# A change to a kernel

A Trainium2 kernel in raw Bass. Each change is traced through the code before it is run; then its result is given, and at the end why.

## The inputs

From the reference program:

~~~python
D_MODEL = 1024
BATCH = 1
SEQ = 512
DEPTH = 2
N_MEM = 256
XA_HEADS = 4
XA_HD = D_MODEL // XA_HEADS
W_A = D_MODEL
H_A = 8
HD_A = W_A // H_A
CONV_A = 4
C_RG = 8.0
W_B = D_MODEL // 2
POOL_WINDOWS = (2, 4, 8, 16)
G_B = len(POOL_WINDOWS)
HD_B = W_B // G_B
IN_AB = 2 * W_A + W_B
OUT_AB = W_A + W_B
CONV_C = 31
D_FF = 3 * D_MODEL
CONV_F = 3
EPS = 1e-6
N_EVEN = (DEPTH + 1) // 2
N_ODD = DEPTH // 2
DEPTH_2 = 1
GRID_W = 64
HEAD_DIM = 64
RWKV_HEADS = 8
RWKV_WIDTH = RWKV_HEADS * HEAD_DIM
DECAY_RANK = 64
ICLR_RANK = 64
GATE_RANK = 128
NA_HEADS = 8
NA_WIDTH = NA_HEADS * HEAD_DIM
NA_MAX_WIN_ROWS = 8
NA_WIN_COLS = 16
N_GROUPS = 4
EXPERTS_PER_GROUP = 8
N_EXPERTS = N_GROUPS * EXPERTS_PER_GROUP
D_EXPERT = 256
TOP_K_IN_GROUP = 2
RMS_EPS = 1e-6
GN_EPS = 64e-5
NEG_INF = -1e30
RWKV_COLS = 3 * RWKV_WIDTH + 2 * DECAY_RANK + 2 * ICLR_RANK + GATE_RANK
NA_COLS = 3 * NA_WIDTH
GATE_COLS = 2 * D_MODEL
IN_COLS = RWKV_COLS + NA_COLS + GATE_COLS
def setup_inputs(seed=0):
    out = dict(first_inputs(seed))
    for name, value in second_inputs(seed + 1).items():
        if name != "x":
            out[name + "_2"] = value
    return out
def setup_inputs(seed=0):
    import zlib
    import numpy as np
    out = dict(_drawn_inputs(seed))
    spreads = {}
    factors = {'a_gate_x_b': 4.694,
     'a_gate_a_b': 8.0,
     'c_b_pw1': 3.386,
     'c_ln_b': 3.149,
     'xa_norm': 4.07,
     'xa_mem_norm': 2.908,
     'lnx_g_2': 2.937,
     'lnx_b_2': 6.447,
     'q_gain_2': 8.0,
     'k_gain_2': 8.0,
     'rpb_2': 7.654,
     'b_gate_2': 8.0,
     'b_router_group_2': 46.943,
     'b_router_expert_2': 3.135}
    for name, (base, spread) in spreads.items():
        noise = np.random.default_rng([zlib.crc32(name.encode()), seed]).standard_normal(out[name].shape)
        drawn = base * np.exp(spread * noise) if base else spread * noise
        out[name] = __import__('jax').numpy.asarray(drawn.astype(out[name].dtype))
    for name, factor in factors.items():
        out[name] = (out[name] * factor).astype(out[name].dtype)
    return out
~~~

## The kernel

This version passes the check below. Parts that the changes do not touch are left out, as marked.

~~~python
import itertools
import math
from contextlib import ExitStack
import numpy as np
import concourse.bass as bass
from concourse import mybir
F32 = mybir.dt.float32
F32R = mybir.dt.float32r
U8 = mybir.dt.uint8
U32 = mybir.dt.uint32
ALU = mybir.AluOpType
ACT = mybir.ActivationFunctionType
AX_X = mybir.AxisListType.X
P = 128
D = 1024
S = 512
# ... lines 17 to 28 left out
HEAD = 64
# ... lines 30 to 42 left out
LEVELS = 6
QUARTER = 32
C_GROUPS = 5
# ... lines 46 to 64 left out
    at, n = {}, 0
    for key, _, _ in _vector_names():
        at[key] = n
# ... lines 68 to 70 left out
        at[key] = n
        n += taps * width // P
    for key in ("q_gain", "k_gain"):
        at[key] = n
# ... lines 75 to 137 left out
def _conv_taps(w):
    p = np.arange(P)
    rows = np.zeros((P, KT, 4, C_GROUPS), np.float32)
# ... lines 141 to 144 left out
    same = (p[:, None] % QUARTER == np.arange(QUARTER)[None, :]).astype(np.float32)
# ... lines 146 to 155 left out
    at, n = {}, 0
    for k, v in arrays.items():
        at[k] = (n, v.shape[1])
        n += v.shape[1]
    return at, n
class Line:
    counting = True
    def __init__(self, sem, step=1):
        self.sem, self.step, self.count, self.value = sem, step, 0, {}
    def mark(self, *event):
        self.count += self.step
        assert self.value.get(event, self.count) == self.count, event
        self.value[event] = self.count
        return self.sem, self.step
    def at(self, *event):
        return self.sem, (self.value.get(event, self.step) if Line.counting else self.value[event])
# ... lines 172 to 174 left out
    def matmul(self, *args, **kw):
        return self
# ... lines 177 to 179 left out
    def then_inc(self, *args):
        return self
    def wait_ge(self, *args):
        return self
def build(nc, stream, vectors, consts, rconsts, x_in, mem_in, gates_w, group_w, lora_w,
# ... lines 185 to 187 left out
    def line(name, step=1):
        lines.append(Line(stack.enter_context(nc.semaphore(name)), step))
# ... lines 190 to 193 left out
    def sb(ctx, name, shape, dt=F32):
        one = ctx.enter_context(nc.sbuf_tensor(name, shape, dt))
        over = math.prod(shape[1:]) * (1 if dt == U8 else 4) % 64
        if 0 < over <= 32:
            ctx.enter_context(nc.sbuf_tensor(f"fill{next(fill)}", [P, 8], F32))
# ... lines 199 to 209 left out
    bank = [stack.enter_context(nc.psum_tensor(f"bank{i}", [P, S], F32)) for i in range(8)]
# ... lines 211 to 289 left out
    PREP_STEPS, DIR_STEPS, TAIL_STEPS, NEXT_AT = 8, 22, 5, 15
# ... lines 291 to 295 left out
        p_gain8 = sb(ph, "p_gain8", [P, 1])
    first_half.close()
    with ExitStack() as ph:
        rc_at, n_rc = _places(_rwkv_consts())
# ... lines 300 to 308 stand in the diff
        na_score = sb(ph, "na_score", [P, 4, S])
        na_pT = sb(ph, "na_pT", [P, 4, S])
        rw_tail = sb(ph, "rw_tail", [P, 2, S])
        na_bias = sb(ph, "na_bias", [P, 2, 10, GRID_W])
        na_out = sb(ph, "na_out", [P, S])
        na_stat = sb(ph, "na_stat", [P, 4, 64])
        for d in range(2):
            of_direction(d, "GA")
        for d in range(2):
            of_direction(d, "X", "LT")
        rw_rkv12 = []
        for part in range(2):
            for i in range(SLOTS):
                place_of = (i - mixers_at) % SLOTS, part
                if place_of in ((0, 1), (1, 0)):
                    rw_rkv12.append(sb(ph, f"rw_rkv{len(rw_rkv12) + 1}", [P, 3, S]))
                    of_direction(len(rw_rkv12) - 1, "U")
                else:
                    for names in {(0, 0): ("XT2",), (1, 1): ("UW",), (2, 0): ("MT2",), (2, 1): ("N", "S")}[place_of]:
# ... lines 328 to 341 stand in the diff
        rw_tokV2 = sb(ph, "rw_tok_V", [P, 2, 4, P])
        rw_up = sb(ph, "rw_lora_w", [P, 3, RW])
        rw_rkv0 = sb(ph, "rw_rkv0", [P, 3, S])
        rw_c = sb(ph, "rw_constants", [P, n_rc])
        rw_masks = sb(ph, "rw_level_masks", [P, 2 * LEVELS, HEAD], U8)
        na_qk = sb(ph, "na_qk", [P, 2, S])
        rw_omka = sb(ph, "rw_omka", [P, 4])
        for d in range(2):
            of_direction(d, "DC")
# ... lines 351 to 426 left out
    def take_bank(T, name, freed_by, *event):
        b = bank_turn[0] % 7
        assert bank_of.get(name, b) == b, name
        bank_turn[0] += 1
        if bank_freed[b]:
            T.wait_ge(*bank_freed[b][0].at(*bank_freed[b][1]))
        bank_freed[b] = (freed_by, event)
        bank_of[name] = b
        return bank[b]
    def held(*name):
        return bank[bank_of[name]]
# ... lines 438 to 453 left out
    def act_split(A, m):
# ... lines 455 to 457 left out
        A.activation(ring(m)["hi"][m % SLOTS][:, :], ring(m)["raw"][m % RAW][:, :], ACT.Copy).then_inc(*w_hi.mark(m))
# ... lines 459 to 468 left out
    def matmul(T, out_ap, lhsT, rhs, first=True, last=True):
        return T.matmul(out_ap, lhsT, rhs, start=first, stop=last, skip_group_check=True)
# ... lines 471 to 474 left out
    def project(T, n, cols, c, acts, tiles, b, done, event, ready=None, width=S, rest=None):
# ... lines 476 to 487 left out
        return V.scalar_tensor_tensor(out=out_ap, in0=in0, scalar=scalar, in1=in1, op0=op0, op1=op1)
    def ts(V, out_ap, a, s1, s2, op0, op1=None):
# ... lines 490 to 498 left out
    def act_norm_tile(A, i, j, x_ready, xg_free=None, square_free=None):
# ... lines 500 to 554 left out
    def pe_norm_sums(T, i):
# ... lines 556 to 560 left out
        matmul(T, bank[7][:, :], const("ones"), square[:, (KT - 1) % 2, :], False, True).then_inc(
            *pe_norm.mark(i, "sum"))
    def act_norm_root(A, i):
        A.wait_ge(*pe_norm.at(i, "sum"))
        A.activation(root[:, :], bank[7][:, :], ACT.Sqrt, scale=1.0 / D, bias=const("eps")).then_inc(
# ... lines 566 to 571 left out
    def pe_out(T, units, cols, acts, tiles, done, tag, i=None, ready=None, opened=None, after=None):
# ... lines 573 to 584 left out
    def act_out(A, units, cols, added, tag, i, xg_free, square_free, beside=None, after=None, taken=0):
# ... lines 586 to 597 left out
    def dve_out(V, units, cols, done, added, tag, i=None, bias=None, beside=None, after=None, taken=0):
# ... lines 599 to 615 left out
        if i is not None and i not in (6, 8):
# ... lines 617 to 742 left out
    def act_decay(A):
        A.wait_ge(*dve_ab.at("s"))
        A.activation(decay_e, decay_s, ACT.Exp, scale=-1.0).then_inc(*act_ab.mark("decay_exp"))
    def act_mixer(A):
# ... lines 747 to 762 left out
        def grouped(*gs):
            for g in gs:
                A.wait_ge(*dve_ab.at("grouped", g))
                A.activation(ab_y_hi[:, 4 + g, :], ab_tmp[g % 2][:, :], ACT.Copy).then_inc(*act_ab.mark("yb_hi", g))
        def multipliers(mine):
# ... lines 768 to 770 left out
            for h in mine:
                A.activation(ab_mult[h], ab_ga[:, h % 4, :], ACT.Tanh, scale=decay_pos[:, h:h + 1]).then_inc(
                    *act_ab.mark("tanh", h))
                A.activation(ab_ga[:, h % 4, :], ab_ga[:, h % 4, :], ACT.Exp, scale=decay_neg[:, h:h + 1]).then_inc(
# ... lines 775 to 1056 left out
    def pe_xa_stage(T, l):
# ... lines 1058 to 1064 left out
        def values(u):
# ... lines 1066 to 1068 left out
            for t in range(2):
                b = take_bank(T, (l, "v", u, t), dve_xa, l, "v", u, t)
                rows = slice(t * P, (t + 1) * P)
# ... lines 1072 to 1296 left out
    def sp_conformer(Y):
        Y.wait_ge(*pe_f.at(0, "x", 2, KT - 1))
        Y.dma_start(c_mem[:, :, :], mem_in).then_inc(*c_mem_load.mark("mem"))
        Y.dma_start(c_rows[:, :], conv_taps).then_inc(*c_rows_load.mark("rows"))
# ... lines 1301 to 1312 left out
    def pe_conformer(T):
# ... lines 1314 to 1319 left out
        def mean(j):
            T.wait_ge(*dve_c.at("h", j))
            matmul(T, bank[7][:, :], const("ones"), c_h[:, j, :], j == 0, j == KT - 1).then_inc(*pe_c.mark("mean", j))
# ... lines 1323 to 1350 left out
    def act_conformer(A):
# ... lines 1352 to 1371 left out
        A.activation(c_mu[:, :], bank[7][:, :], ACT.Copy, scale=1.0 / D).then_inc(*act_c.mark("mean"))
# ... lines 1373 to 1381 left out
        for j in range(KT):
# ... lines 1383 to 1385 left out
            A.activation(c_s_hi[:, j, :], c_h[:, j, :], ACT.Copy).then_inc(*act_c.mark("s_hi", j))
        act_out(A, units_of("pw2", 4), 2 * P, dve_c, ("x",), 4, pe_c.at("c2", KT - 1), None)
    def dve_conformer(V):
# ... lines 1389 to 1393 left out
        def weights(j):
            if j >= 2:
                V.wait_ge(*pe_c.at("conv", j - 2))
            else:
                V.wait_ge(*c_rows_load.at("rows"))
# ... lines 1399 to 1534 left out
    def pe_second(T, first):
# ... lines 1536 to 1544 left out
        for u in range(2):
# ... lines 1546 to 1548 left out
            for t in range(4):
                rows = slice(t * P, (t + 1) * P)
# ... lines 1551 to 1565 left out
        for m in range(2 * KT):
# ... lines 1567 to 1571 left out
            if m == FIRST_AT:
                T.wait_ge(*rw_const_load.at("up"))
# ... lines 1574 to 1576 left out
    def act_second(A, first):
        A.wait_ge(*x_spilled[0].at("x"))
        for s, (name, u, c, mu) in enumerate(p_shifts):
# ... lines 1580 to 1584 left out
            A.activation(shift_target(s), p_shift[:, s % 2, :], ACT.Copy, scale=p_mu0[:, mu:mu + 1]).then_inc(
# ... lines 1586 to 1619 left out
    def dve_second(V, first):
# ... lines 1621 to 1625 left out
        ts(V, p_gain8[:, :], vcol("q_gain"), HEAD ** -0.5, None, ALU.mult).then_inc(*dve_p.mark("gain8"))
# ... lines 1627 to 1670 left out
        for m in range(2 * KT):
# ... lines 1672 to 1680 left out
            if m == FIRST_AT:
                V.wait_ge(*rw_const_load.at("up"))
                V.tensor_copy(rw_masks[:, :, :].rearrange("p m c -> p (m c)"), rw_masks_f32).then_inc(
# ... lines 1684 to 1697 left out
    def side_by_side(quarter, tail, attention, first):
        heads, others, running, begun, step = [attention()], [], [(0, first)], 1, PREP_STEPS
        while heads or others or running:
            if begun < 4 and step == begun * NEXT_AT:
# ... lines 1702 to 1709 left out
            if step * 7 % 10 < 7:
                advance(heads)
            step += 1
    def steps(n):
        for step in range(n):
            yield
    def rconst(name):
        a, n = rc_at[name]
# ... lines 1718 to 1723 stand in the diff
        return ap.unsqueeze(1).to_broadcast([P, n, HEAD])
    def blocks(b, n):
        return b[:, 0:n * HEAD].rearrange("p (n c) -> p n c", c=HEAD)
    def fours(q):
        return slice(4 * q, 4 * q + 4)
    def quad(b):
        return b[:, :].rearrange("p (t c) -> p t c", t=4)
    def by_chunk(ap):
        return ap.rearrange("p (c t) -> p c t", t=CHUNK)
    def even_odd(ap):
        return ap.rearrange("p (i e) j -> p e i j", e=2)
    rw_masks_f32 = x[:, 3:5, :].rearrange("p a b -> p (a b)")[:, 0:2 * LEVELS * HEAD]
# ... lines 1736 to 1743 left out
    def wait_stored(E):
        for i in range(P_GATE + 2 * KT - STAGES, P_GATE + 2 * KT):
            E.wait_ge(*p_store[i % STAGES].at(i))
# ... lines 1747 to 1755 left out
    def sp_before_combine(Y):
        for d in range(2):
            Y.wait_ge(*pe_rw[d].at("UW", 3, 1))
# ... lines 1759 to 1769 left out
    def sp_first(Y):
# ... lines 1771 to 1773 left out
        Y.dma_start(rw_up[:, :, :], lora_w).then_inc(*rw_const_load.mark("up"))
# ... lines 1775 to 1780 left out
    def sp_mixers(Y):
# ... lines 1782 to 1795 left out
        def attention():
# ... lines 1797 to 1800 left out
            for t in range(4):
# ... lines 1802 to 1805 left out
                for half in range(2):
# ... lines 1807 to 1809 left out
                    for a in range(2):
                        for par in range(2):
                            at = 1 - a + 4 * (1 - half)
                            Y.dma_start(na_bias[a * HEAD:(a + 1) * HEAD, par, :, :],
                                        bias_na[2 * t + par, at:at + 10, :, :].rearrange("m q k -> q m k")).then_inc(
# ... lines 1815 to 1828 left out
        for step in range(PREP_STEPS):
            advance(first)
        side_by_side(quarter, tail, attention, first)
    def pe_parts(T):
        def quarter(t):
            return [key(t)] + [direction(t, d) for d in range(2)]
        def head_sums(T, b, squares):
            for i in range(4):
                mm = matmul(T, b[:, 2 * i:2 * i + 2], squares[:, i * P:(i + 1) * P], const("head_ones")[:, 0:P:HEAD])
            return mm
        def spread(T, b, columns):
            for i in range(4):
                for e in range(2):
                    mm = matmul(T, b[half_rows(e), i * P:(i + 1) * P],
                                columns[:, 2 * i + e:2 * i + e + 1].to_broadcast([P, HEAD]), const("ident"))
# ... lines 1844 to 1857 left out
            b = take_bank(T, ("kk_inv", t), dve_kk, "kk", t)
            T.wait_ge(*dve_kk.at("inv", t))
            mm = spread(T, b, kk_inv)
            mm.then_inc(*pe_kk.mark("inv", t))
# ... lines 1862 to 1869 stand in the diff
                b = take_bank(T, (name, t, d), by_act, name, t)
                matmul(T, b[:, :], rw_up[half_rows(d), m, t * P:(t + 1) * P], low[half_rows(d), :]).then_inc(
                    *done.mark(name, t))
            yield from steps(PREP_STEPS - 1 - d)
            b = take_bank(T, ("At", t, d), by_act, "At", t, 1)
            T.wait_ge(*by_dve.at("A", t))
# ... lines 1876 to 1881 stand in the diff
                    for q in range(2):
                        for e in range(2):
                            rows, c = half_rows(q ^ e), half_rows(2 * i + e)
                            mm = matmul(T, b[q][half_rows(e ^ cross), i * HEAD:(i + 1) * HEAD], lhs[rows, c],
                                        rhs[rows, c])
                        if i == 3:
                            mm.then_inc(*done.mark(name, t, q))
            def block_product(b, n, e, out_half, lhs, rhs):
# ... lines 1890 to 1900 stand in the diff
            for q in range(2):
                T.wait_ge(*by_dve.at("lak", t, q))
            for par in range(2):
                for i in range(4):
                    for e in range(2):
                        mm = matmul(T, b[half_rows(e), (4 * par + i) * HEAD:(4 * par + i + 1) * HEAD],
                                    one["U"][half_rows(e), block_at(par, e, i), :],
                                    rw_tokV[half_rows(e), i, par * HEAD:(par + 1) * HEAD])
            mm.then_inc(*done.mark("G", t))
# ... lines 1910 to 1916 stand in the diff
                    for e in range(2):
# ... lines 1918 to 1927 stand in the diff
                    T.wait_ge(*pool_rw[d].at(name, t))
                    for i in range(4):
                        mm = T.transpose(b[:, i * P:(i + 1) * P], src[:, i * P:(i + 1) * P], const("ident"))
                    mm.then_inc(*done.mark(name, t))
                T.wait_ge(*by_act.at("U", t, l))
                if l < LEVELS - 1:
                    b_x = take_bank(T, ("X", t, d, l), by_dve, "X", t, l)
                b = take_bank(T, ("XT", t, d, l), by_dve, "XT", t, l)
                for n in range(8):
                    for e in range(2):
                        if l < LEVELS - 1:
                            mx = block_product(b_x, n, e, 1 - e, XT, one["U"])
                        mm = block_product(b, n, e, e, one["U"], XT)
                if l < LEVELS - 1:
                    mx.then_inc(*done.mark("X", t, l))
                mm.then_inc(*done.mark("XT", t, l))
                yield
            T.wait_ge(*by_dve.at("XT", t, LEVELS - 1))
            T.wait_ge(*by_act.at("G", t))
            for par in range(2):
                b = take_bank(T, ("UW", t, d, par), by_act, "UW", t, par)
                for i in range(4):
                    for e in range(2):
                        mm = matmul(T, b[half_rows(e), i * P:(i + 1) * P], XT[half_rows(e), block_at(par, e, i), :],
                                    one["GA"][half_rows(e), par, i, :])
# ... lines 1953 to 1969 stand in the diff
                T.wait_ge(*(act_tail.at("y", t - 1) if t else act_norm.at(7, "root")))
            def y_within(q):
                T.wait_ge(*by_dve.at("Lrk", t, q))
# ... lines 1973 to 1991 stand in the diff
                b = take_bank(T, ("S", t, d, step), by_dve, "S", t, step)
                c = order[step]
                T.wait_ge(*by_dve.at("S", t, step - 1))
                for par in range(2):
                    hc = slice(par * HEAD, (par + 1) * HEAD)
# ... lines 1997 to 2003 stand in the diff
                for par in range(2):
                    hc = slice(par * HEAD, (par + 1) * HEAD)
                    o = slice(c * CHUNK, (c + 1) * CHUNK)
                    mm = matmul(T, bank[7][hc, o], one["S"][hc, c, :], R[hc, o], False, d == 1 and c == 7)
# ... lines 2008 to 2030 left out
        def attention():
            for u in range(8):
# ... lines 2033 to 2037 left out
                for i in na_order:
                    qt, hc = 2 * half + i % 2, half_rows(i // 2)
                    b = take_bank(T, ("na_s", u, i), dve_na, "score", u, i)
                    matmul(T, b[:, :], na_qk[hc, 0, qt * P:(qt + 1) * P], na_qk[hc, 1, :]).then_inc(
# ... lines 2042 to 2058 left out
                for k in range(4):
                    T.wait_ge(*act_na.at("pT", u, k))
                    for par in range(2):
                        hc = half_rows(par)
# ... lines 2063 to 2066 left out
    def act_parts(A):
        def quarter(t):
            return [key(t)] + [direction(t, d) for d in range(2)]
        def act_identities(t, d):
            one, done = rw[d], act_rw[d]
            A.activation(one["X"][:, :, :], repeated(rconst("ident2"), 8), ACT.Copy).then_inc(*done.mark("X", t))
            if t >= 2:
                A.wait_ge(*pe_rw[d].at("UW", t - 2, 1))
            A.activation(one["XT2"][:, t % 2], repeated(rconst("ident2"), 8), ACT.Copy).then_inc(*done.mark("XT", t))
        def key(t):
# ... lines 2077 to 2086 left out
            A.activation(rw_tokV2[:, t % 2], quad(held("tokV", t)), ACT.Copy).then_inc(*act_kk.mark("tokV", t))
        def direction(t, d):
            done, by_pe, by_dve = act_rw[d], pe_rw[d], dve_rw[d]
            one = rw[d]
# ... lines 2091 to 2093 left out
            dR, dA, dH = (t2, t3, t0) if d == 0 else (t1, t0, t3)
            A.wait_ge(*by_pe.at("lw", t))
            if t:
                A.wait_ge(*pool_rw[d].at("tokB", t - 1))
            A.activation(t0, held("lw", t, d)[:, :], ACT.Sigmoid, bias=vcol(w0, t)).then_inc(*done.mark("lw", t))
            A.wait_ge(*by_pe.at("a", t))
            A.activation(t1, held("a", t, d)[:, :], ACT.Sigmoid, bias=vcol(a0, t)).then_inc(*done.mark("a", t))
            yield from steps(3)
            if t:
                A.wait_ge(*pe_rw[d].at("U", t - 1, LEVELS - 1))
                act_identities(t, d)
            yield
            A.wait_ge(*by_dve.at("cumulative", t))
# ... lines 2107 to 2118 stand in the diff
            yield from steps(PREP_STEPS - 6 - d)
            if t == 0:
                A.wait_ge(*pe_p.at("logit", 2 * KT - 1))
                act_identities(t, d)
            A.wait_ge(*by_pe.at("At", t))
            if t:
                A.wait_ge(*by_pe.at("UW", t - 1, 1))
            for par in range(2):
# ... lines 2127 to 2135 stand in the diff
            A.activation(one["GA"][:, :, :, 0:HEAD], held("G", t, d)[:, :].rearrange("p (a t c) -> p a t c", a=2, t=4),
                         ACT.Copy).then_inc(*done.mark("G", t))
            for l in range(1, LEVELS):
                A.wait_ge(*by_pe.at("U", t, l))
                A.activation(one["U"][:, :, :], blocks(held("U", t, d, l), 8), ACT.Copy).then_inc(*done.mark("U", t, l))
                yield
                if l == 3 or l == 4:
                    name = ("tokB", "tokK")[l - 3]
                    A.wait_ge(*by_pe.at(name, t))
                    if t:
# ... lines 2146 to 2152 stand in the diff
                if t:
                    A.wait_ge(*by_pe.at("y", t - 1))
                A.activation(one["UW"][:, par, :, :], quad(held("UW", t, d, par)), ACT.Copy).then_inc(
                    *done.mark("UW", t, par))
            yield
            for step in range(8):
                yield
        def tail(t):
# ... lines 2161 to 2166 left out
            A.activation(rw_tail[:, 0, :], bank[7][:, :], ACT.Copy).then_inc(*act_tail.mark("y", t))
# ... lines 2168 to 2172 left out
            A.activation(tail_root, held("tail_var", t)[:, 0:8], ACT.Sqrt, scale=1.0 / HEAD,
                         bias=const("gn_eps")).then_inc(*act_tail.mark("root", t))
            if t == 3:
                A.wait_ge(*y_reload[0].at("y"))
                for k in range(3):
                    A.activation(mix_y_hi[:, k, :], y_tile(0, k), ACT.Copy).then_inc(*act_mix.mark("y_hi", 0, k))
            for step in range(TAIL_STEPS - 2):
                yield
        def attention():
            for u in range(8):
# ... lines 2183 to 2194 left out
                for k in range(4):
                    A.wait_ge(*pe_na.at("t", u, k))
                    A.activation(na_pT[:, k, :], held("na_t", u, k)[:, :], ACT.Copy).then_inc(
# ... lines 2198 to 2204 left out
                A.activation(na_out[:, 2 * P * half:2 * P * (half + 1)], held("na_o", u)[:, 0:2 * P], ACT.Copy).then_inc(
# ... lines 2206 to 2211 left out
    def dve_parts(V):
        def quarter(t):
            return [key(t)] + [direction(t, d) for d in range(2)]
        def key(t):
            V.wait_ge(*rkv_load[t % 3][1].at(t))
            ts(V, rw_kk[:, :], rkv_of(t)[1], vcol("k_k", t), None, ALU.mult).then_inc(*dve_kk.mark("k", t))
            for step in range(2):
# ... lines 2219 to 2222 left out
            V.wait_ge(*pe_kk.at("inv", t))
            V.tensor_tensor(rw_kk[:, :], rw_kk[:, :], held("kk_inv", t)[:, :], ALU.mult).then_inc(
                *dve_kk.mark("kk", t))
        def direction(t, d):
            done, by_pe, by_act = dve_rw[d], pe_rw[d], act_rw[d]
# ... lines 2228 to 2235 stand in the diff
            up, low = up_low[d]
            yield from steps(2 + d)
            V.wait_ge(*by_act.at("lw", t))
            ts(V, t0, t0, -float(np.exp(-0.5)), None, ALU.mult).then_inc(*done.mark("lw", t))
            V.wait_ge(*done.now())
            V.tensor_tensor_scan(t2, rconst("reset"), t0, 0.0, ALU.mult, ALU.add).then_inc(*done.mark("cumulative", t))
            yield
            V.wait_ge(*by_act.at("a", t))
            if t:
                V.wait_ge(*by_pe.at("tokK", t - 1))
                V.wait_ge(*pool_rw[d].at("tokB", t - 1))
            ts(V, Kh, t1, vcol("k_a", t), rw_omka[:, t:t + 1], ALU.mult, ALU.add).then_inc(*done.mark("kd0", t))
            V.wait_ge(*done.now())
            V.tensor_tensor(Kh, Kh, k_, ALU.mult).then_inc(*done.mark("kd", t))
            V.wait_ge(*done.at("cumulative", t))
            V.tensor_tensor(t3, t2, t0, ALU.subtract).then_inc(*done.mark("before", t))
            yield
            V.wait_ge(*dve_kk.at("kk", t))
            V.tensor_tensor(Bh, kk, t1, ALU.mult).then_inc(*done.mark("kka", t))
# ... lines 2255 to 2264 left out
            V.wait_ge(*by_act.at("R", t))
            V.tensor_tensor(R, R, r_, ALU.mult).then_inc(*done.mark("R", t))
            V.wait_ge(*by_act.at("A", t))
            stt(V, A_, A_, -1.0, kk, ALU.mult, ALU.mult).then_inc(*done.mark("A", t))
            yield
            V.wait_ge(*by_act.at("B", t))
            V.tensor_tensor(K, B, Kh, ALU.mult).then_inc(*done.mark("K", t))
# ... lines 2272 to 2303 stand in the diff
                                      blocks(held("X", t, d, l), 8)).then_inc(*done.mark("X", t, l))
                V.wait_ge(*by_pe.at("XT", t, l))
                V.copy_predicated(XT[:, :, :], repeated(rw_masks[:, 2 * l + up, :], 8),
                                  blocks(held("XT", t, d, l), 8)).then_inc(*done.mark("XT", t, l))
                yield
            yield
# ... lines 2310 to 2323 stand in the diff
            V.memset(St[:, order[0], :], 0.0).then_inc(*done.mark("S", t, -1))
            for step in range(7):
                yield
                c, c_next = order[step], order[step + 1]
                V.wait_ge(*by_pe.at("S", t, step))
                if step == 0:
                    V.wait_ge(*done.at("N", t, 1))
                V.tensor_tensor(St[:, c_next, :], held("S", t, d, step)[:, 0:HEAD], N_[:, c, :], ALU.add).then_inc(
                    *done.mark("S", t, step))
            yield
        def tail(t):
# ... lines 2335 to 2342 left out
            stt(V, yt, held("tail_sum", t)[:, :], -1.0 / HEAD, yt, ALU.mult, ALU.add).then_inc(
# ... lines 2344 to 2364 left out
        def attention():
            for u in range(8):
                yield
                for i in na_order:
                    st = na_stat[:, i, 0:4]
                    at = 2 - 2 * (i % 2)
                    rows = na_bias[:, i // 2, at:at + 8, :].rearrange("p m k -> p (m k)")
# ... lines 2372 to 2376 left out
                    V.tensor_tensor(na_score[:, i, :], held("na_s", u, i)[:, :], rows, ALU.add).then_inc(
# ... lines 2378 to 2394 left out
    def pool_parts(G):
        def quarter(t):
            return [direction(t, d) for d in range(2)]
        def pool_decays(t, d):
# ... lines 2399 to 2402 left out
            G.tensor_tensor(one["MT2"][:, t % 2], rconst("ident2").unsqueeze(1).to_broadcast([P, 8, HEAD]),
                            one["DC"][:, :].unsqueeze(2).to_broadcast([P, 8, HEAD]), ALU.mult).then_inc(
                *pool_rw[d].mark("MT", t))
        def direction(t, d):
            done, by_act, by_dve = pool_rw[d], act_rw[d], dve_rw[d]
            one = rw[d]
            Bh, Kh, ksum = one["Bh"][:, :], one["Kh"][:, :], rw_ksum[:, t % 2, :]
            dH = rw_temps[d][0 if d == 0 else 3]
            yield from steps(3 + d)
            G.wait_ge(*by_dve.at("kd", t))
            if t >= 2:
                G.wait_ge(*dve_tail.at("scaled", t - 2))
            if d == 1:
                G.wait_ge(*dve_rw[0].at("kd", t))
                G.tensor_tensor(ksum, rw[0]["Kh"][:, :], Kh, ALU.add).then_inc(*done.mark("ksum", t))
# ... lines 2418 to 2422 left out
            G.wait_ge(*by_act.at("H", t))
            G.wait_ge(*by_dve.at("K", t))
            if d == 0:
                G.wait_ge(*pool_rw[1].at("ksum", t))
            G.tensor_tensor(Kh, Kh, dH, ALU.mult).then_inc(*done.mark("tokK", t))
            G.wait_ge(*by_dve.at("B", t))
            G.tensor_tensor(Bh, Bh, dH, ALU.mult).then_inc(*done.mark("tokB", t))
# ... lines 2430 to 2453 left out
    def pe_combine(T):
# ... lines 2455 to 2469 left out
        for k in range(KT):
            if k == 2:
                T.wait_ge(*act_norm.at(8, "square", KT - 1))
                matmul(T, bank[7][:, :], const("ones"), square[:, (KT - 1) % 2, :], False, True).then_inc(
# ... lines 2474 to 2485 left out
    def act_combine(A):
        for side, name in enumerate(("o_rwkv", "o_na")):
# ... lines 2488 to 2492 left out
            for k in range(0 if side else 3, 4):
                A.activation(mix_y_hi[:, k, :], y_tile(side, k), ACT.Copy).then_inc(*act_mix.mark("y_hi", side, k))
            for half in range(2):
                if (side, half) != (0, 0):
                    act_take(A, place[(name, half)])
                if side:
                    for j in range(4 * half, 4 * half + 4):
                        A.wait_ge(*dve_mix.at("sum", j))
                        A.activation(mix_z_hi[:, j, :], mix_gate[:, j % 4, :], ACT.Copy).then_inc(
# ... lines 2502 to 2591 left out
        row = (3 * e + u) * P
# ... lines 2593 to 2599 left out
    def sp_experts(Y):
# ... lines 2601 to 2607 left out
        for t in range(4):
            Y.dma_start(h_rows[t * P:(t + 1) * P, :], row_of(t, slice(0, D))).then_inc(*h_store.mark(t))
# ... lines 2610 to 2632 left out
    def pe_rows_of_tile(T, j):
# ... lines 2634 to 2637 left out
        mm.then_inc(*pe_e.mark("rows", j))
# ... lines 2639 to 2721 left out
    def act_h_tile(A, j):
        if j >= 4:
            A.wait_ge(*pe_e.at("rows", j - 2))
# ... lines 2725 to 2727 left out
    def act_rows_of_tile(A, j):
        A.wait_ge(*pe_e.at("rows", j))
# ... lines 2730 to 2733 left out
    def act_turn_rows(A, k):
# ... lines 2735 to 2737 left out
        A.activation(e_h_turned[:, k % 2, 0:4, :], held("turn", k, 0)[:, :].rearrange("p (k c) -> p k c", k=4),
                     ACT.Copy).then_inc(*act_e.mark("h_turned", k, 0))
    def act_experts(A):
# ... lines 2741 to 2747 left out
        A.activation(r_g_tmp, r_g_tmp, ACT.Exp).then_inc(*act_e.mark("g_exp"))
        A.activation(r_w2, r_w2, ACT.Exp).then_inc(*act_e.mark("w2_exp"))
        A.wait_ge(*h_store.at(3))
        act_turn_rows(A, 0)
        for k in range(PAIRS + 1):
# ... lines 2753 to 2760 left out
            if k >= 1:
# ... lines 2762 to 2764 left out
                A.activation(e_y_row[:, (k - 1) % 2, 0:S], held("down", k - 1, 0)[:, :], ACT.Copy).then_inc(
# ... lines 2766 to 2819 left out
        for c, one in enumerate((r_one1, r_one2)):
# ... lines 2821 to 2824 left out
        V.tensor_tensor(r_both.rearrange("p e t -> p t e"), r_choice[0], r_choice[1], ALU.add).then_inc(*dve_e.mark("both"))
# ... lines 2826 to 2901 left out
            V.tensor_tensor(e_w_index[:, :, u], r_owner, econst("row")[:, u:u + 1].to_broadcast([P, SPARE]),
                            ALU.add).then_inc(*dve_e.mark("w_index", u))
# ... lines 2904 to 3053 left out
        for step in range(PREP_STEPS):
# ... lines 3055 to 3071 left out
        for one in lines:
# ... lines 3073 to 3084 left out
def _unit_arrays(inp):
# ... lines 3086 to 3099 left out
    for l in range(DEPTH):
        for m in "kvqo":
            w[f"w{m}{l}"] = pack(inp[f"xa_w{m}"][l], 2 * P)
        up = inp["f_w_up"][l]
# ... lines 3104 to 3182 left out
~~~

## The check

Each version is built for the chip and then run in the instruction-level simulator with its race detector on. The run must end, and the outputs must be finite and agree with the reference within bounds. A version can fail by a data race, a semaphore race, a deadlock, NaN or inf, wrong values, a read of memory that it has not written, or a refusal by the build. The simulator fills memory that was never written with NaN and refuses most reads of bytes that still belong to an earlier tile.

## Change 1, to the kernel above

~~~diff
--- before.py
+++ after.py
@@ -300,9 +300,9 @@
         rw = [{}, {}]
         def of_direction(d, *names):
             for m in names:
-                shape = {"R2": [P, 2, S], "MT2": [P, 2, 8, HEAD], "XT2": [P, 2, 8, HEAD], "tokB": [P, 4, P],
+                shape = {"AR": [P, 3, S], "TB": [P, 16, HEAD], "MT2": [P, 2, 8, HEAD], "XT2": [P, 2, 8, HEAD],
                          "tokK": [P, 4, P], "GA": [P, 2, 4, P], "UW": [P, 2, 4, P], "DC": [P, 8]}.get(m, None)
-                if m in ("A", "B", "K", "Bh", "Kh"):
+                if m in ("B", "K", "Bh", "Kh"):
                     shape = [P, S]
                 rw[d][m] = sb(ph, f"rw_{m}{d}", shape or [P, 8, HEAD])
         na_v = sb(ph, "na_v", [P, 2, 4, P])
@@ -328,14 +328,14 @@
                         for d in range(2):
                             of_direction(d, names)
         for d in range(2):
-            of_direction(d, "tokB", "tokK")
+            of_direction(d, "TB", "tokK")
         for d in range(2):
-            of_direction(d, "Lrb", "Lrk")
+            of_direction(d, "Lrk")
         rw_gap = sb(ph, "rw_gap", [P, 264])
         for d in range(2):
-            of_direction(d, "A", "B", "K", "Bh", "Kh")
+            of_direction(d, "B", "K", "Bh", "Kh")
         for d in range(2):
-            of_direction(d, "R2")
+            of_direction(d, "AR")
         rw_key = sb(ph, "rw_key", [P, 2, S])
         rw_kk = sb(ph, "rw_kk", [P, S])
         rw_ksum = sb(ph, "rw_ksum", [P, 2, S])
@@ -1718,6 +1718,20 @@
         return rw_c[:, a:a + n]
     def block_at(par, e, i):
         return 4 * (par ^ e) + i
+    def r_of(d, t):
+        return rw[d]["AR"][:, 2 * (t % 2), :]
+    def a_of(d):
+        return rw[d]["AR"][:, 1, :]
+    def ar_of(d, t):
+        return rw[d]["AR"][:, t % 2:t % 2 + 2, :]
+    def tok_b(d):
+        return rw[d]["TB"][:, 0:8, :].rearrange("p (i a) c -> p i (a c)", a=2)
+    def low_rb(d):
+        return rw[d]["TB"][:, 8:16, :]
+    def two_of(b, rows, i):
+        return b[rows, i * P:(i + 1) * P].rearrange("p (w c) -> p w c", w=2)
+    def part_of(b, w):
+        return b[:, :].rearrange("p (i w c) -> p w i c", w=2, c=HEAD)[:, w]
     def half_rows(e):
         return slice(e * CHUNK, (e + 1) * CHUNK)
     def repeated(ap, n):
@@ -1862,8 +1876,8 @@
         def direction(t, d):
             done, by_act, by_dve = pe_rw[d], act_rw[d], dve_rw[d]
             one, rw_tokV = rw[d], rw_tokV2[:, t % 2]
-            R, MT = one["R2"][:, t % 2, :], one["MT2"][:, t % 2]
-            A_, B, K, Bh, Kh = [one[m][:, :] for m in ("A", "B", "K", "Bh", "Kh")]
+            R, A_, AR, MT = r_of(d, t), a_of(d), ar_of(d, t), one["MT2"][:, t % 2]
+            B, K, Bh, Kh = [one[m][:, :] for m in ("B", "K", "Bh", "Kh")]
             XT = one["XT2"][:, t % 2]
             yield from steps(1 + d)
             for m, (name, low) in enumerate((("lw", wl), ("a", al))):
@@ -1876,6 +1890,15 @@
             for i in range(4):
                 mm = T.transpose(b[:, i * P:(i + 1) * P], A_[:, i * P:(i + 1) * P], const("ident"))
             mm.then_inc(*done.mark("At", t))
+            def pair_products(name, lhs, freed):
+                b = [take_bank(T, (name, t, d, q), by_dve, freed, t, q) for q in range(2)]
+                for i in range(4):
+                    for q in range(2):
+                        for e in range(2):
+                            rows, c = half_rows(q ^ e), half_rows(2 * i + e)
+                            mm = matmul(T, two_of(b[q], half_rows(e), i), lhs[rows, c], AR[rows, :, c])
+                        if i == 3:
+                            mm.then_inc(*done.mark(name, t, q))
             def products(name, lhs, rhs, freed_by, freed, cross=0):
                 b = [take_bank(T, (name, t, d, q), freed_by, freed, t, q) for q in range(2)]
                 for i in range(4):
@@ -1890,11 +1913,11 @@
                 return matmul(T, b[half_rows(out_half), n * HEAD:(n + 1) * HEAD], lhs[half_rows(e), n, :],
                               rhs[half_rows(e), n, :])
             T.wait_ge(*by_dve.at("B", t))
+            pair_products("BA", B, "Lrb")
             products("AB", A_, B, by_dve, "X0", 1)
-            products("BL", B, A_, by_act, "LT", 1)
-            products("BA", B, A_, by_dve, "XT0")
-            yield
-            products("KA", K, A_, by_dve, "lak")
+            yield
+            T.wait_ge(*by_dve.at("K", t))
+            pair_products("KA", K, "Lrk")
             yield
             b = take_bank(T, ("G", t, d), by_act, "G", t)
             T.wait_ge(*act_kk.at("tokV", t))
@@ -1910,7 +1933,7 @@
             for l in range(1, LEVELS):
                 b = take_bank(T, ("U", t, d, l), by_act, "U", t, l)
                 if l == 1:
-                    T.wait_ge(*by_act.at("LT", t, 1))
+                    T.wait_ge(*by_act.at("LT", t, 1, 1))
                 else:
                     T.wait_ge(*by_dve.at("XT", t, l - 1))
                 for n in range(8):
@@ -1918,10 +1941,6 @@
                         mm = block_product(b, n, 1 - e, e, one["LT"], one["X"])
                 mm.then_inc(*done.mark("U", t, l))
                 yield
-                if l == 1:
-                    products("BR", B, R, by_dve, "Lrb")
-                if l == 2:
-                    products("KR", K, R, by_dve, "Lrk")
                 if l == 3 or l == 4:
                     name, src = (("tokB", Bh), ("tokK", Kh))[l - 3]
                     b = take_bank(T, (name, t, d), by_act, name, t)
@@ -1953,17 +1972,21 @@
                 mm.then_inc(*done.mark("UW", t, par))
             yield
             T.wait_ge(*by_act.at("UW", t, 1))
-            b_eo = [take_bank(T, ("MN", t, d, e), by_dve, "N", t, e) for e in range(2)]
-            UW, tokB, tokK = one["UW"], one["tokB"], one["tokK"]
+            b_mz = [take_bank(T, ("MZ", t, d, e), by_dve, "Z", t, e) for e in range(2)]
+            b_n = [take_bank(T, ("N", t, d, e), by_dve, "N", t, e) for e in range(2)]
+            UW, TB, tokB, tokK = one["UW"], one["TB"], tok_b(d), one["tokK"]
+            for q in range(2):
+                T.wait_ge(*by_dve.at("Lrb", t, q))
             corners = [(par, e, half_rows(par), half_rows(e)) for par in range(2) for e in range(2)]
             for i in range(4):
-                o, o2 = slice(i * HEAD, (i + 1) * HEAD), slice((4 + i) * HEAD, (5 + i) * HEAD)
+                o = slice(i * HEAD, (i + 1) * HEAD)
                 for par, e, hc, rows in corners:
-                    matmul(T, b_eo[e][hc, o], UW[rows, par, i, HEAD:P], tokB[rows, i, hc])
+                    at, n = 2 * i + par, 8 + block_at(par, e, i)
+                    matmul(T, two_of(b_mz[e], hc, i), UW[rows, par, i, HEAD:P], TB[rows, at:n + 1:n - at, :])
                 for par, e, hc, rows in corners:
-                    matmul(T, b_eo[e][hc, o2], tokB[rows, i, hc], UW[rows, par, i, 0:HEAD], True, False)
+                    matmul(T, b_n[e][hc, o], tokB[rows, i, hc], UW[rows, par, i, 0:HEAD], True, False)
                 for par, e, hc, rows in corners:
-                    mm = matmul(T, b_eo[e][hc, o2], tokK[rows, i, hc], rw_tokV[rows, i, hc], False, True)
+                    mm = matmul(T, b_n[e][hc, o], tokK[rows, i, hc], rw_tokV[rows, i, hc], False, True)
             mm.then_inc(*done.mark("MN", t))
             opened = d == 1
             if not opened:
@@ -1973,19 +1996,12 @@
                 for i in range(4):
                     at = [(q ^ e, half_rows(q ^ e), half_rows(e), half_rows(2 * i + e)) for e in range(2)]
                     for par, hc, rows, o in at:
-                        matmul(T, bank[7][hc, o], UW[rows, par, i, 0:HEAD], one["Lrb"][rows, 4 * q + i, :],
+                        matmul(T, bank[7][hc, o], UW[rows, par, i, 0:HEAD], TB[rows, 8 + 4 * q + i, :],
                                not opened and q == 0 and i == 0, False)
                     for par, hc, rows, o in at:
-                        matmul(T, bank[7][hc, o], rw_tokV[rows, i, hc], one["Lrk"][rows, 4 * q + i, :], False, False)
+                        mm = matmul(T, bank[7][hc, o], rw_tokV[rows, i, hc], one["Lrk"][rows, 4 * q + i, :], False, False)
+                return mm
             y_within(0)
-            b_z = [take_bank(T, ("Z", t, d, e), by_dve, "Z", t, e) for e in range(2)]
-            for i in range(4):
-                for q in range(2):
-                    for e in range(2):
-                        par, n = q ^ e, 4 * q + i
-                        mm = matmul(T, b_z[e][half_rows(par), i * HEAD:(i + 1) * HEAD], UW[half_rows(e), par, i, HEAD:P],
-                                    one["Lrb"][half_rows(e), n, :])
-            mm.then_inc(*done.mark("Z", t))
             order = chunk_order[d]
             for step in range(7):
                 yield
@@ -1997,7 +2013,7 @@
                     mm = matmul(T, b[hc, 0:HEAD], MT[hc, c, :], one["S"][hc, c, :])
                 mm.then_inc(*done.mark("S", t, step))
                 if step == 1:
-                    y_within(1)
+                    y_within(1).then_inc(*done.mark("within", t))
             yield
             T.wait_ge(*by_dve.at("S", t, 6))
             for c in range(8):
@@ -2107,12 +2123,12 @@
             A.wait_ge(*by_dve.at("rest", t))
             if t:
                 A.wait_ge(*pool_rw[d].at("MT", t - 1))
-                A.wait_ge(*by_pe.at("KR", t - 1, 1))
+                A.wait_ge(*by_pe.at("KA", t - 1, 1))
             if t >= 2:
                 A.wait_ge(*by_pe.at("y", t - 2))
             A.activation(one["DC"][:, :], by_chunk(t2)[:, :, CHUNK - 1], ACT.Exp).then_inc(*done.mark("DC", t))
-            A.activation(one["R2"][:, t % 2, :], dR, ACT.Exp).then_inc(*done.mark("R", t))
-            A.activation(one["A"][:, :], dA, ACT.Exp).then_inc(*done.mark("A", t))
+            A.activation(r_of(d, t), dR, ACT.Exp).then_inc(*done.mark("R", t))
+            A.activation(a_of(d), dA, ACT.Exp).then_inc(*done.mark("A", t))
             A.activation(one["B"][:, :], dR, ACT.Exp, scale=-1.0).then_inc(*done.mark("B", t))
             yield
             A.activation(dH, dH, ACT.Exp).then_inc(*done.mark("H", t))
@@ -2127,9 +2143,11 @@
                 A.activation(one["GA"][:, par, :, HEAD:P], quad(held("At", t, d))[:, :, par * HEAD:(par + 1) * HEAD],
                              ACT.Copy).then_inc(*done.mark("At", t, par))
             for q in range(2):
-                A.wait_ge(*by_pe.at("BL", t, q))
-                A.activation(one["LT"][:, fours(q), :], blocks(held("BL", t, d, q), 4), ACT.Copy).then_inc(
-                    *done.mark("LT", t, q))
+                A.wait_ge(*by_dve.at("XT0", t, q))
+                for e in range(2):
+                    A.activation(one["LT"][half_rows(1 - e), fours(q), :],
+                                 part_of(held("BA", t, d, q), (t + 1) % 2)[half_rows(e)], ACT.Copy).then_inc(
+                        *done.mark("LT", t, q, e))
             yield
             yield
             A.wait_ge(*by_pe.at("G", t))
@@ -2146,7 +2164,8 @@
                         A.wait_ge(*by_pe.at("MN", t - 1))
                     else:
                         wait_stored(A)
-                    A.activation(one[name][:, :, :], quad(held(name, t, d)), ACT.Copy).then_inc(*done.mark(name, t))
+                    A.activation(tok_b(d) if l == 3 else one["tokK"][:, :, :], quad(held(name, t, d)), ACT.Copy).then_inc(
+                        *done.mark(name, t))
                 yield
             for par in range(2):
                 A.wait_ge(*by_pe.at("UW", t, par))
@@ -2228,8 +2247,8 @@
             one = rw[d]
             r_, k_, v_ = rkv_of(t)
             kk = rw_kk[:, :]
-            R, MT = one["R2"][:, t % 2, :], one["MT2"][:, t % 2]
-            A_, B, K, Bh, Kh = [one[m][:, :] for m in ("A", "B", "K", "Bh", "Kh")]
+            R, A_, MT = r_of(d, t), a_of(d), one["MT2"][:, t % 2]
+            B, K, Bh, Kh = [one[m][:, :] for m in ("B", "K", "Bh", "Kh")]
             N_, St = one["N"], one["S"]
             XT = one["XT2"][:, t % 2]
             t0, t1, t2, t3 = rw_temps[d]
@@ -2272,32 +2291,33 @@
             V.tensor_tensor(B, B, Bh, ALU.mult).then_inc(*done.mark("B", t))
             yield from steps(PREP_STEPS - 6 - d)
             for q in range(2):
+                V.wait_ge(*by_pe.at("BA", t, q))
+                V.wait_ge(*by_act.at("XT", t))
+                V.copy_predicated(XT[:, fours(q), :], repeated(rw_masks[:, up, :], 4),
+                                  part_of(held("BA", t, d, q), (t + 1) % 2)).then_inc(*done.mark("XT0", t, q))
+            for q in range(2):
                 V.wait_ge(*by_pe.at("AB", t, q))
-                V.wait_ge(*by_act.at("XT", t))
                 V.copy_predicated(one["X"][:, fours(q), :], repeated(rw_masks[:, low, :], 4),
                                   blocks(held("AB", t, d, q), 4)).then_inc(*done.mark("X0", t, q))
+            if t == 0:
+                wait_stored(V)
+            else:
+                V.wait_ge(*by_pe.at("within", t - 1))
+            V.wait_ge(*by_act.at("LT", t, 1, 1))
             for q in range(2):
-                V.wait_ge(*by_pe.at("BA", t, q))
-                V.copy_predicated(XT[:, fours(q), :], repeated(rw_masks[:, up, :], 4),
-                                  blocks(held("BA", t, d, q), 4)).then_inc(*done.mark("XT0", t, q))
+                V.tensor_tensor(low_rb(d)[:, fours(q), :], part_of(held("BA", t, d, q), t % 2),
+                                repeated(rconst(f"incl{up}"), 4), ALU.mult).then_inc(*done.mark("Lrb", t, q))
             yield
             for q in range(2):
                 V.wait_ge(*by_pe.at("KA", t, q))
-                V.tensor_tensor(one["U"][:, fours(q), :], blocks(held("KA", t, d, q), 4),
+                V.tensor_tensor(one["U"][:, fours(q), :], part_of(held("KA", t, d, q), (t + 1) % 2),
                                 repeated(rconst(f"strict{up}"), 4), ALU.mult).then_inc(*done.mark("lak", t, q))
+            for q in range(2):
+                V.tensor_tensor(one["Lrk"][:, fours(q), :], part_of(held("KA", t, d, q), t % 2),
+                                repeated(rconst(f"incl{up}"), 4), ALU.mult).then_inc(*done.mark("Lrk", t, q))
             yield
             for l in range(1, LEVELS):
                 yield
-                if l == 1 or l == 2:
-                    name, product = (("Lrb", "BR"), ("Lrk", "KR"))[l - 1]
-                    if t == 0:
-                        wait_stored(V)
-                    for q in range(2):
-                        V.wait_ge(*by_pe.at(product, t, q))
-                        if t:
-                            V.wait_ge(*by_pe.at("S", t - 1, 2))
-                        V.tensor_tensor(one[name][:, fours(q), :], blocks(held(product, t, d, q), 4),
-                                        repeated(rconst(f"incl{up}"), 4), ALU.mult).then_inc(*done.mark(name, t, q))
                 if l < LEVELS - 1:
                     V.wait_ge(*by_pe.at("X", t, l))
                     V.copy_predicated(one["X"][:, :, :], repeated(rw_masks[:, 2 * l + low, :], 8),
@@ -2310,14 +2330,12 @@
             V.wait_ge(*by_pe.at("MN", t))
             V.wait_ge(*pool_rw[d].at("MT", t))
             for e in range(2):
-                mn = held("MN", t, d, e)[:, :].rearrange("p (m c j) -> p m c j", m=2, c=4)
-                V.tensor_tensor(even_odd(MT[:, :, :])[:, e], even_odd(MT[:, :, :])[:, e], mn[:, 0], ALU.add).then_inc(
-                    *done.mark("MT", t, e))
-                V.tensor_copy(even_odd(N_[:, :, :])[:, e], mn[:, 1]).then_inc(*done.mark("N", t, e))
-            V.wait_ge(*by_pe.at("Z", t))
+                V.tensor_tensor(even_odd(MT[:, :, :])[:, e], even_odd(MT[:, :, :])[:, e],
+                                part_of(held("MZ", t, d, e), 0), ALU.add).then_inc(*done.mark("MT", t, e))
+                V.tensor_copy(even_odd(N_[:, :, :])[:, e], blocks(held("N", t, d, e), 4)).then_inc(*done.mark("N", t, e))
             for e in range(2):
                 chunks = R.rearrange("p (i e c) -> p e i c", e=2, c=CHUNK)[:, e]
-                V.tensor_tensor(chunks, chunks, blocks(held("Z", t, d, e), 4), ALU.add).then_inc(*done.mark("Z", t, e))
+                V.tensor_tensor(chunks, chunks, part_of(held("MZ", t, d, e), 1), ALU.add).then_inc(*done.mark("Z", t, e))
             order = chunk_order[d]
             if t:
                 V.wait_ge(*by_pe.at("y", t - 1))
~~~

### Trace

1. Hunks in order.
- 300: "R2" and "A" merge into "AR" [P,3,S]; "tokB" and "Lrb" merge into "TB" [P,16,HEAD].
- 328: allocation order TB, tokK, Lrk, gap, B, K, Bh, Kh, AR.
- 1718: views r_of (slot 0 or 2), a_of (slot 1), ar_of, tok_b, low_rb, two_of, part_of.
- 1876, 2247: R and A_ come from AR.
- 1890, 1913: pair_products BA (freed by DVE "Lrb") and KA (freed by "Lrk"); BL removed; PE waits for "K".
- 1933: U level 1 waits ("LT",t,1,1).
- 1941: BR and KR removed.
- 1972: banks MZ and N, two each; waits "Lrb".
- 1996, 2013: Z merged into MZ; new mark "within".
- 2123: ACT waits KA in place of KR.
- 2143: ACT copies LT out of the BA banks into the other partition half.
- 2164: tokB lands in TB.
- 2291, 2330: DVE order XT0, X0, Lrb, lak, Lrk; MT, N, Z from MZ and N.

2. Space. Per direction, old: R2 4096 + A 2048 + tokB 2048 + Lrb 2048 = 10240 bytes. New: AR 6144 + TB 4096 = 10240. TB0, tokK0, TB1, tokK1, Lrk0, Lrk1 fill 16384 bytes before `rw_gap`, as the eight old tiles did. No growth.

3. Slots. t=0: ar_of is slots 0:2, so w0=R, w1=A; `(t + 1) % 2`=1 picks A and `t % 2`=0 picks R. t=1: slots 1:3, w0=A, w1=R; the picks are 0 and 1. t=2 repeats t=0, t=3 repeats t=1. Indices agree.

4. pair_products. The rhs `AR[rows, :, c]` is [64,2,64] and `two_of` is [64,2,64]; four i fill 512 fp32, one bank. For fixed q the two e use different row tiles and write different output halves, hence different quadrants. R is written before the "A" mark on DVE, and PE waits `by_dve.at("A", t)`. Both inputs are ready.

5. LT layout. Old BL with cross=1 put the block for e on half 1-e. The copy writes `half_rows(1 - e)` from `half_rows(e)`, the same layout. Start partitions 0 and 64 each come from dim 0; the Trainium skill does not say whether ScalarE may shift partitions this way, so this stays a small build risk.

6. Do ACT and DVE meet in a BA bank? The Trainium skill, "PSUM — Partial Sum Buffer", states that two engines in one bank and quadrant collide, reads included. ACT reads BA[q] after `by_dve.at("XT0", t, q)`. DVE touches BA[0] only in XT0 q=0, then in Lrb, behind `by_act.at("LT", t, 1, 1)`. While ACT reads BA[0], DVE reads BA[1] and then AB. ACT reads BA[1] only after XT0 q=1. The bank is released by "Lrb", which follows the LT wait. Closed by those two waits.

7. Bank rotation: can PE wait for a free event that needs a matmul PE has not issued? `take_bank` waits for the holder seven takes back. Within the first step PE takes At, BA0, BA1, AB0, AB1: five banks per direction. Direction 0 yields 7 steps and direction 1 yields 6, while DVE and ACT yield 2+d before `PREP_STEPS - 6 - d`. Lrb needs XT0, X0 (AB, issued in the same PE step) and LT. All are produced in that step by matmuls issued before any later take. If direction 1 follows in the same step, its BA1 and AB0 wait for direction 0's At and Lrb0, which depend only on issued work. Old count was seven banks a step, so pressure fell.

8. The new DVE waits inside that step. `by_pe.at("within", t - 1)` sits before Lrb. Where does PE issue it? Counting from the At step as 0: KA step 1, G step 2, levels take two yields each, steps 3 to 12, UW step 13, MN step 14, S steps 0..6 at 15..21, y at 22. Check with DIR_STEPS=22: At step 0 ends at the first yield, KA at step 1, second yield, G and U level 1 share step 2 (no yield between). Levels then fill steps 2 to 11, UW 12, MN 13, S 14..20, y 21: 22 steps, matching the constant. "within" is marked at S step 1, step 15.

9. Quarter t starts when `step == begun * NEXT_AT`, with `step` beginning at PREP_STEPS=8. Quarter 0 does its step 0 at global 8, so "within" (0) falls at 8+15=23. Quarter 1 starts at 15 and reaches its step 0 after the prep yields: d=0 yields 1+7=8, d=1 yields 2+6=8, so global 23. Both fall in the same global step. The `running` list holds older quarters first as initialised; the advancing lines 1702 to 1709 are left out. With quarter t-1 first, PE issues S step 1 and y_within(1) for both directions before At and BA of quarter t, and DVE does S step 1 of t-1 before waiting. With that order no cycle forms. The old wait on ("S", t-1, 2) at level 1 was later and is replaced by one that covers exactly the last readers of low_rb and Lrk.

10. For t=0, `wait_stored(V)` moves earlier, to global 8. It waits for stores of the 2*KT logits; ACT already waits `pe_p.at("logit", 2 * KT - 1)` in this step, and DVE's logit work precedes the mixers. What the stores depend on is left out.

11. Write-after-read on A, B, K, R. ACT rewrites A and B for t after ("KA", t-1, 1). Matmuls complete in program order, so BA and AB are finished too, and KA is now the last reader of A. DVE's K write follows ACT "B", so KA's read of K is covered. DVE's Z add writes R(t) after "MN", later than KA. Slot R(t) is rewritten after ("y", t-2). Closed.

12. MZ. par=0,e=0,i=0: at=0, n=8, step 8, blocks 0 and 8. par=1,e=0,i=3: at=7, n=15. par=0,e=1,i=3: at=6, n=15, step 9. par=1,e=1,i=3: at=7, n=11, step 4. Block 2i+par is `tokB[rows, i, hc]`; block n-8 = 4(par^e)+i matches the old Z. tokB(t) is complete through ACT order and the "UW" wait. Its overwrite waits ("MN", t-1), which also covers MZ's read of low_rb.

13. Accumulation. The N group keeps start/accumulate per i in its own bank; a later start clears bits only of finished groups. Four banks in MN: MZ freed by Z, N by N. Direction 1's fourth take waits direction 0's Z0, needing only "MN" and pool "MT". S step 0 then waits a bank. Does anything order PE's MT read after DVE's MT add? The wait ("S", t, -1) follows it on DVE. The y matmuls follow ("S", t, 6), after Z.

14. Removed waits. DVE's Lrk reads KA after both KA waits. `by_act.at("XT", t)` moved to XT0 and covers X, written earlier by ACT. The U overwrite in lak follows KA(t), after PE's old reads. LT(t) overwrite follows BA(t) through XT0. G waits "lak" while DVE reads KA banks only.

15. Weighing. No fault follows from the printed lines. The riskiest new access is ACT's read of the BA banks beside DVE, closed by the XT0 and ("LT", t, 1, 1) waits. Residual risks are the same-step "within" order and the partition-shifted copy. The forecast is a pass.

Verdict before the run: it passes the check (chance of passing: 66 in 100).

### Result

The version passed the check. It also gave the right result on a Trainium2 chip.

## Why change 1 passed

A near version failed with a data race:

~~~text
PsumBankConflict: PSUM bank conflict (core 0): PE WRITE(bank7) and the earlier PE WRITE(bank7) both use PSUM bank 7, partitions 64-95, and nothing orders them: the earlier instruction is PE instruction #8683 and engine PE is only synchronized with PE instructions through #8603. PSUM collision: two Tensor Engine matmuls from different row tiles (stationary operands at SBUF partitions 64 and 0, tiling mode 64x64) write the same PSUM bank quadrant (partitions 64-127 and 64-127) without ordering. The PE array runs different row tiles of one tiling mode concurrently; on trn2 this is NRT error 1004 (PSUM_COLLISION) at 4 or more fp32 columns per matmul and silently wrong sums at 1-2 columns.
[cut]
~~~

From that version to this one:

~~~diff
--- before.py
+++ after.py
@@ -2013,5 +2013,5 @@
                     mm = matmul(T, b[hc, 0:HEAD], MT[hc, c, :], one["S"][hc, c, :])
                 mm.then_inc(*done.mark("S", t, step))
-                if step == 0:
+                if step == 1:
                     y_within(1).then_inc(*done.mark("within", t))
             yield
~~~

The most fragile place is `bank[7]`. `y_within(q)` writes half `q ^ e` from stationary rows `half_rows(e)`. So `y_within(0)` writes partitions 64-127 from rows 64, and `y_within(1)` writes them from rows 0. The message and the Trainium skill, "PSUM — Partial Sum Buffer", give the same rule: matmuls of different row tiles of one tiling mode must not write one bank quadrant unordered, and queue order does not suffice.

`if step == 1:`, kept from the earlier kernel, closes this. At step 1 PE waits `by_dve.at("S", t, step - 1)`. DVE marks that event after `by_pe.at("S", t, step)` for step 0, whose matmuls follow `y_within(0)`.

With `if step == 0:` PE has, besides the waits inside `take_bank` and `y_within`, only ("S", t, -1). DVE marks it after `by_pe.at("MN", t)`, which PE marks before `y_within(0)`. The message names no lines. Likely #8603 ends direction 0's MN and #8683 ends direction 1's `y_within(0)`: 16 + 48 + 16 = 80 matmuls, the gap between the ids, and that last matmul has rows 64 and output 64-127. The near version on a chip: not run.

The new sharing of the BA banks holds through `A.wait_ge(*by_dve.at("XT0", t, q))` and `V.wait_ge(*by_act.at("LT", t, 1, 1))`.

The trace in hindsight. The forecast was right. Steps 6, 9 and 11 carried it. No step tested the row tiles of `y_within(0)` against `y_within(1)` in `bank[7]`, where the near version broke; step 4 applied that rule to `pair_products` alone.

Step 7 is false in "DVE and ACT yield 2+d before": DVE's printed yields there are 2+d plus three more, and ACT's are `steps(3)` plus two more, with further lines left out. Step 8 corrected its own count; 22 steps and "within" at 15 hold.

Steps 9 and 10 rested on left-out lines. The result settles the same-step "within" order, the earlier `wait_stored(V)` and, through the build and the chip run, the partition-shifted LT copy of step 5.

To carry over. When a change removes or moves matmuls and marks around several writers of one PSUM bank, list each writer's stationary rows and output quadrant. For any two with different row tiles of one tiling mode on the same quadrant, find a PE wait whose chain goes back to a mark on the earlier writer or on a matmul issued after it, or an explicit drain between the two.
